# A change to a kernel

A Trainium2 kernel in Tile. Each change is traced through the code before it is run; then its result is given, and at the end why.

## The inputs

From the reference program:

~~~python
D_MODEL = 2048
BATCH = 1
SEQ = 256
DEPTH = 1
GRID_W = 64
MIX_W = D_MODEL
RWKV_W = MIX_W // 2
ATTN_W = MIX_W - RWKV_W
HEAD_DIM = 64
RWKV_HEADS = RWKV_W // HEAD_DIM
ATTN_Q_HEADS = ATTN_W // HEAD_DIM
ATTN_KV_HEADS = 4
KV_GROUPS = ATTN_Q_HEADS // ATTN_KV_HEADS
KV_W = ATTN_KV_HEADS * HEAD_DIM
DECAY_LORA = 96
AAA_LORA = 96
GATE_LORA = 256
GN_EPS = 64e-5
ROPE_THETA = 10000.0
ROPE_AXIS_DIM = HEAD_DIM // 2
Q_BLOCK = 128
NORM_EPS = 1e-6
PEER_HEADS = 8
PEER_KEY_DIM = 256
PEER_HALF = PEER_KEY_DIM // 2
N_KEYS = 128
N_EXPERTS = N_KEYS * N_KEYS
PEER_TOPK = 16
PEER_CHUNK = 128
RWKV_SPLITS = (RWKV_W, 2 * RWKV_W, 3 * RWKV_W,
               3 * RWKV_W + DECAY_LORA, 3 * RWKV_W + 2 * DECAY_LORA,
               3 * RWKV_W + 2 * DECAY_LORA + AAA_LORA, 3 * RWKV_W + 2 * DECAY_LORA + 2 * AAA_LORA)
RWKV_COLS = 3 * RWKV_W + 2 * DECAY_LORA + 2 * AAA_LORA + GATE_LORA
IN_SPLITS = (RWKV_COLS, RWKV_COLS + ATTN_W, RWKV_COLS + ATTN_W + KV_W)
def setup_inputs(seed: int = 0) -> dict:
    key = jax.random.key(seed)
    ks = jax.random.split(key, 32)
    L, D, C = DEPTH, D_MODEL, RWKV_W
    nrm = lambda k, shape, scale: jax.random.normal(k, shape, jnp.float32) * scale
    return {
        "x": nrm(ks[0], (BATCH, SEQ, D), 1.0),
        "w_in": nrm(ks[1], (L, D, IN_COLS), D ** -0.5),
        "mu_prev": jax.random.uniform(ks[2], (L, RWKV_COLS), jnp.float32, 0.0, 0.5),
        "mu_next": jax.random.uniform(ks[3], (L, RWKV_COLS), jnp.float32, 0.0, 0.5),
        "w0": jax.random.uniform(ks[4], (L, 2, C), jnp.float32, -6.0, -1.0),
        "w2": nrm(ks[5], (L, 2, DECAY_LORA, C), 0.5 * DECAY_LORA ** -0.5),
        "a0": nrm(ks[6], (L, 2, C), 0.1),
        "a2": nrm(ks[7], (L, 2, AAA_LORA, C), AAA_LORA ** -0.5),
        "g2": nrm(ks[8], (L, GATE_LORA, C), GATE_LORA ** -0.5),
        "k_k": 0.85 + nrm(ks[9], (L, C), 0.05),
        "k_a": 1.0 + nrm(ks[10], (L, C), 0.05),
        "r_k": nrm(ks[11], (L, RWKV_HEADS, HEAD_DIM), 0.1),
        "lnx_w": 1.0 + nrm(ks[12], (L, C), 0.02),
        "lnx_b": nrm(ks[13], (L, C), 0.01),
        "q_norm_w": 1.0 + nrm(ks[14], (L, HEAD_DIM), 0.02),
        "k_norm_w": 1.0 + nrm(ks[15], (L, HEAD_DIM), 0.02),
        "w_out": nrm(ks[16], (L, MIX_W, D), MIX_W ** -0.5),
        "norm1_w": 1.0 + nrm(ks[17], (L, D), 0.02),
        "norm2_w": 1.0 + nrm(ks[18], (L, D), 0.02),
        "w_pq": nrm(ks[19], (L, D, PEER_HEADS * PEER_KEY_DIM), D ** -0.5),
        "sub_keys": nrm(ks[20], (L, PEER_HEADS, 2, N_KEYS, PEER_HALF), PEER_HALF ** -0.5),
        "u_tab": nrm(ks[21], (L, N_EXPERTS, D), D ** -0.5),
        "v_tab": nrm(ks[22], (L, N_EXPERTS, D), 0.1),
        "normf_w": 1.0 + nrm(ks[23], (D,), 0.02),
    }
def setup_inputs(seed=0):
    import zlib
    import numpy as np
    out = dict(_drawn_inputs(seed))
    spreads = {}
    factors = {'w2': 5.91,
     'a0': 3.881,
     'k_k': 13.094,
     'k_a': 2.672,
     'lnx_w': 32.976,
     'lnx_b': 59.427,
     'q_norm_w': 8.0,
     'k_norm_w': 8.0,
     'norm1_w': 3.825,
     'norm2_w': 34.085,
     'normf_w': 8.29}
    for name, (base, spread) in spreads.items():
        noise = np.random.default_rng([zlib.crc32(name.encode()), seed]).standard_normal(out[name].shape)
        drawn = base * np.exp(spread * noise) if base else spread * noise
        out[name] = __import__('jax').numpy.asarray(drawn.astype(out[name].dtype))
    for name, factor in factors.items():
        out[name] = (out[name] * factor).astype(out[name].dtype)
    return out
~~~

## The kernel

This version passes the check below. Parts that the changes do not touch are left out, as marked.

~~~python
import math
import numpy as np
import concourse.bass as bass
import concourse.tile as tile
from concourse import mybir
F = mybir.dt.float32
R = mybir.dt.float32r
BF = mybir.dt.bfloat16
U32 = mybir.dt.uint32
I32 = mybir.dt.int32
AF = mybir.ActivationFunctionType
OP = mybir.AluOpType
AX = mybir.AxisListType
PSUM = bass.MemoryType.PSUM
DRAM = bass.MemoryType.DRAM
PRM = {}
_o = 0
for _n, _w in (("mp", 30), ("mn", 30), ("w0", 16), ("a0", 16), ("kk", 8), ("ka", 8), ("rk", 8),
               ("lw", 8), ("lb", 8), ("qn", 1), ("kn", 1), ("n1", 16), ("n2", 16)):
    PRM[_n] = (_o, _w)
    _o += _w
NPRM = _o
CST = {}
_o = 0
for _n, _w in (("ident", 128), ("ones", 128), ("bones", 128), ("ml", 64), ("mr", 64),
               ("md", 32), ("h01", 2), ("carry", 256), ("iota", 128)):
    CST[_n] = (_o, _w)
    _o += _w
NCST = _o
RAWB = 4
NSB = 26
AHEAD = 3
ROUTE = 21
IRATE = (3, 4)
STEP = 2000
EXPC = float(np.exp(-0.5))
def constants():
    c = np.zeros((128, NCST), np.float32)
    def put(n, v):
        o, w = CST[n]
        c[:, o:o + w] = v.reshape(128, w)
    p = np.arange(128)
    h, l = p // 64, p % 64
    j = np.arange(64)
    put("ident", np.eye(128))
    put("ones", np.ones((128, 128)))
    put("bones", (h[:, None] == h[None]).astype(float))
    put("ml", (l[:, None] < j[None]).astype(float))
    put("mr", (l[:, None] <= j[None]).astype(float))
    put("md", -(l[:, None] % 32 < np.arange(32)[None]).astype(float))
    put("h01", np.stack([l < 32, l >= 32], 1).astype(float))
    put("carry", np.tile((np.arange(256) % 64 != 0).astype(float), (128, 1)))
    rot = np.zeros((128, 128))
    for q in range(128):
        b = q % 32
        if b < 16:
            rot[q + 16, q] = -1.0
        else:
            rot[q - 16, q] = 1.0
    swp = np.zeros((128, 128))
    swp[p, (p + 64) % 128] = 1.0
    t = np.arange(256)
    inv = (np.float32(10000.0) ** (-np.arange(0, 32, 2, dtype=np.float32) / np.float32(32))).astype(np.float32)
    ang = np.zeros((128, 256), np.float32)
    for q in range(128):
        pos = (t // 64 if (q % 64) < 32 else t % 64).astype(np.float32)
        ang[q] = pos * inv[q % 16]
    put("iota", np.tile(np.arange(128.0), (128, 1)))
    return c, np.concatenate([rot, swp, np.cos(ang), np.sin(ang)], 1).astype(np.float32)
def layout(i):
# ... lines 71 to 84 left out
    def put(n, v):
        a, wd = PRM[n]
        prm[:v.shape[0], a:a + wd] = v
# ... lines 88 to 99 left out
    put("qn", np.tile(f("q_norm_w")[0], 2)[:, None])
    put("kn", np.tile(f("k_norm_w")[0], 2)[:, None])
# ... lines 102 to 106 left out
    o["l2"] = np.ascontiguousarray(l2.transpose(2, 1, 0, 3))
    o["g2"] = np.ascontiguousarray(f("g2")[0].reshape(2, 128, 4, 256).transpose(2, 1, 0, 3))
    o["wout"] = np.ascontiguousarray(f("w_out")[0].reshape(16, 128, 16, 128).transpose(2, 1, 0, 3))
    o["wpq"] = np.ascontiguousarray(f("w_pq")[0].reshape(16, 128, 16, 128).transpose(2, 1, 0, 3))
# ... lines 111 to 115 left out
class Counted:
    def __init__(self, engine):
        self.engine, self.n = engine, 0
    def __getattr__(self, name):
        f = getattr(self.engine, name)
        def run(*args, **kw):
            size = lambda x: math.prod(x.shape[1:]) if hasattr(x, "shape") else 0
            self.n += 60 + max(map(size, args[:2]))
            return f(*args, **kw)
        return run
def body(tc, a, out, dbg={}):
    nc = tc.nc
    V, S, G, T = Counted(nc.vector), nc.scalar, nc.gpsimd, nc.tensor
    open_pools = []
    def pool(name, bufs=1, space=None, side=None):
        kw = {k: v for k, v in (("space", space), ("side", side)) if v is not None}
        if space is None or space == PSUM:
            kw["reuse_waits"] = "tile"
        c = tc.tile_pool(name=name, bufs=bufs, **kw)
        p = c.__enter__()
        open_pools.append((p, c))
        return p
    def close(*ps_):
        for q in ps_:
            i = [x[0] for x in open_pools].index(q)
            open_pools.pop(i)[1].__exit__(None, None, None)
    def tap(name, t):
        if name in dbg:
            nc.sync.dma_start(dbg[name], t)
    def mm(o, l, r, start=True, stop=True):
        T.matmul(o, l, r, start=start, stop=stop, skip_group_check=True)
    def act(o, i, f=AF.Copy, **kw):
        S.activation(o, i, f, **kw)
    def tt(e, o, x, y, op):
        e.tensor_tensor(o, x, y, op=op)
    const = pool("const")
    cst = const.tile([128, NCST], F)
    prm = const.tile([128, NPRM], F)
    nc.sync.dma_start(prm, a["prm"])
    C = lambda n: cst[:, CST[n][0]:CST[n][0] + CST[n][1]]
    Pm = lambda n, j=0, w=1: prm[:, PRM[n][0] + j:PRM[n][0] + j + w]
    ident, ones, bones = C("ident"), C("ones"), C("bones")
    der = const.tile([128, 30 + 16 + 16 + 8 + 8], F)
# ... lines 159 to 170 left out
    rstdb = const.tile([128, 256], F)
    xtp = pool("xtp", side="right")
    def hole(k, shape, dt=F):
        return (xtp if k < 4 else ldp).tile(shape, dt, name=f"h{k}")
    yp = pool("yp", side="right")
    sgl = yp.tile([128, 2, 256], F)
    def mm3(ps, sH, sL, mH, mL, start, stop):
        mm(ps, sH, mH, start, False)
        mm(ps, sH, mL, False, False)
        mm(ps, sL, mH, False, stop)
    def rsqrt(pool_, o, x, n, scale, add, guard=None):
        w = pool_.tile([128, 4, n], F, name=f"rs{n}")
# ... lines 183 to 187 left out
        for it in range(3):
            tt(V, q, y, y, OP.mult)
            tt(V, q, q, h, OP.mult)
            V.scalar_tensor_tensor(o if it == 2 else y, q, 1.5, y, op0=OP.add, op1=OP.mult)
        if guard is not None:
            V.tensor_scalar(o, o, guard, None, op0=OP.min)
    def spread(p, s):
        for b in range(2):
            T.transpose(p[:, b * 128:(b + 1) * 128], s[:, b], ident)
    pp = pool("pp", 2, PSUM)
    ps = pool("ps", 1, PSUM)
    NB = {"pr": 2, "pt": 1, "pc": 3}
    def bank(tag="pr"):
        return ps.tile([128, 512], F, name=tag, bufs=NB[tag])
    def pj(w=256):
        return pp.tile([128, w], F, name="pj")
    two = lambda p: p.rearrange("p (a b) -> p a b", a=2)
    stp = pool("st2")
    todo, raws, hl = [], {}, {}
    at_ = {"load": 0, "split": 0, "use": 0}
    def load_piece():
        i = at_["load"]
        raws[i] = stp.tile([128, 8, 128], F, name="raw", bufs=RAWB)
        todo[i][0](raws[i])
        at_["load"] += 1
    def split_piece():
        i = at_["split"]
        raw = raws.pop(i)
        H = stp.tile([128, 8, 128], R, name="wH", bufs=AHEAD + 1)
        L = stp.tile([128, 8, 128], R, name="wL", bufs=AHEAD + 1)
        act(H, raw)
        tt(todo[i][2], L, raw, H.bitcast(F), OP.subtract)
        hl[i] = (H, L)
        at_["split"] += 1
    def go():
        i = at_["use"]
        while at_["load"] < min(len(todo), i + AHEAD + RAWB):
            if at_["load"] >= at_["split"] + RAWB:
                split_piece()
            load_piece()
        while at_["split"] < min(len(todo), i + AHEAD + 1):
            split_piece()
        todo[i][1](*hl.pop(i))
        at_["use"] += 1
    def from_rows(src):
        return lambda raw: nc.sync.dma_start(raw, src)
    tasks = []
    def step():
        V.n = 0
        for t in list(tasks):
            tasks.remove(t)
            if next(t, StopIteration) is not StopIteration:
                tasks.append(t)
            if V.n >= STEP:
                break
    xp, done, zs, sgl_, tl_ = {}, set(), {}, [], []
    def x_block(n, c, evict):
        def use(H, L):
            if c == 0:
                xp[n] = bank()[:, :256] if n == 24 else pj()
            for k in range(8):
                mm3(xp[n], H[:, k], L[:, k], xS[:, c + k, 0], xS[:, c + k, 1], c + k == 0, c + k == 15)
            if c:
                tasks.append(evict(n, xp.pop(n)))
        return from_rows(a["win"][n, :, c:c + 8, :]), use, V
    def shift(n, p, zs):
        z = pools.get("at2", wk).tile([128, 256], F, name="z", bufs=2)
        tt(V, z, p, rstdb, OP.mult)
        act(zs, z, AF.Identity, scale=c0[:, n:n + 1])
        yield
        V.scalar_tensor_tensor(zs[:, 1:], z[:, :-1], Pm("mp", n), zs[:, 1:], op0=OP.mult, op1=OP.add)
        V.scalar_tensor_tensor(zs[:, :-1], z[:, 1:], Pm("mn", n), zs[:, :-1], op0=OP.mult, op1=OP.add)
    def ev_lora(n, p):
        if n == 24:
            tl_.append(wk.tile([128, 4, 256], F, name="tl"))
        t = tl_[0][:, n - 24] if n < 28 else sgl[:, n - 28]
        yield from shift(n, p, t)
        yield
        if n < 26:
            act(t, t, AF.Tanh)
        if n == 27:
            done.add("tl")
        elif n > 27:
            act(t, t, AF.Tanh, scale=0.5)
            G.tensor_scalar(t, t, 0.5, 0.5, op0=OP.mult, op1=OP.add)
            done.add(n)
    def ev_unit(n, p):
        nm, u, i = "rkv"[n // 8], n % 8 // 2, n % 2
        if i == 0:
            zs[nm, u] = wk.tile([128, 2, 256], F, name="z" + nm, bufs=2)
        yield from shift(n, p, zs[nm, u][:, i])
        done.add((n,))
    def ev_attn(n, p):
        g = (n - 30) // 2
        if g not in zA:
            zA[g] = (at if g in (0, 4) else pools["at2"]).tile([128, 2, 256], F, name=f"zA{g}")
        tt(V, zA[g][:, n % 2], p, rstdb, OP.mult)
        done.add((n,))
        yield
    pv2, vA, zA, pools = [], [], {}, {}
    def v_piece(c):
        def use(H, L):
            if c == 0:
                pv2.extend(pj() for _ in range(2))
                vA.append(at.tile([128, 2, 256], F, name="vA"))
            H, L = (t.rearrange("p (a b) n -> p a (b n)", b=2) for t in (H, L))
            for k in range(4):
                kk_ = 4 * c + k
                for b in range(2):
                    s = slice(b * 128, (b + 1) * 128)
                    mm3(pv2[b], xS[:, kk_, 0, s], xS[:, kk_, 1, s], H[:, k], L[:, k], kk_ == 0, kk_ == 15)
            if c == 3:
                for b in range(2):
                    act(vA[0][:, b], pv2[b], AF.Identity, scale=rstd[:, b])
                done.add("V")
        return (lambda raw: nc.sync.dma_start(raw.rearrange("p (a b) n -> p a (b n)", b=2),
                                              a["wv"][:, 4 * c:4 * c + 4, :])), use, V
    def out_attn(n):
        def use(H, L):
            p = pj()
            for k in range(8):
                mm3(p, H[:, k], L[:, k], yS[0][:, 8 + k, 0], yS[0][:, 8 + k, 1], k == 0, k == 7)
            tasks.append(add_out([(n, p)]))
        return from_rows(a["wout"][n, :, 8:16, :]), use, V
    def add_out(ps_):
        for n, p in ps_:
            tt(V, x2(n), p, x2(n), OP.add)
        yield
    def two_rows(m, c):
        def load(raw):
            nc.sync.dma_start(raw.rearrange("p (n k) m -> p n k m", n=2),
                              a["wout"][2 * m:2 * m + 2, :, c:c + 4, :].rearrange("n p k m -> p n k m"))
        return load
    def out_scan(m):
        def use(H, L):
            o = []
            for i in range(2):
                p = pj()
                for k in range(4):
                    mm3(p, H[:, 4 * i + k], L[:, 4 * i + k], yS[0][:, k, 0], yS[0][:, k, 1], k == 0, k == 3)
                o.append((2 * m + i, p))
            tasks.append(add_out(o))
        return two_rows(m, 0), use, V
    sqs = {}
    def square_sum(n):
        for b in range(2):
            mm(pss[:, b:b + 1], sqs[n][:, b * 128:(b + 1) * 128], ones[:, 0:1], n + b == 3, n == 15)
    def late(m):
        def use(H, L):
            for i in range(2):
                n = 2 * m + i
                p = bank()[:, :256] if n % 2 else pj()
                for k in range(4):
                    mm3(p, H[:, 4 * i + k], L[:, 4 * i + k], yS[0][:, 4 + k, 0], yS[0][:, 4 + k, 1], k == 0, k == 3)
                if n:
                    rest(n - 1)
                tt(V, x2(n), p, x2(n), OP.add)
                act(hh[:, n, 0], x2(n), AF.Copy, scale=Pm("n2", n))
                if n % 4 == 0:
                    sq[0] = s2p.tile([128, 4, 256], F, name="sq", bufs=2)
                act(sq[0][:, n % 4], x2(n), AF.Square)
        return two_rows(m, 4), use, V
    def rest(n):
        V.scalar_tensor_tensor(hh[:, n, 1], x2(n), Pm("n2", n), hh[:, n, 0].bitcast(F), op0=OP.mult, op1=OP.subtract)
        if n % 4 == 3:
            sqs[n] = s2p.tile([128, 256], F, name="sm", bufs=2)
            V.tensor_reduce(sqs[n], sq[0].rearrange("p k t -> p t k"), axis=AX.X, op=OP.add)
    sq = [None]
    LOW = -3.4e38
    qs, qp = {}, {}
    def wide(p, H, L, c):
        for k in range(8):
            mm(p, H[:, k], hh[:, c + k].rearrange("p x t -> p (x t)"), c + k == 0, False)
            mm(p[:, 0:256], L[:, k], hh[:, c + k, 0], False, c + k == 15)
    def query(n, c):
        def use(H, L):
            if c == 0:
                qp[n] = bank() if n % 2 else pj(512)
            wide(qp[n], H, L, c)
            if c:
                p = qp.pop(n)
                qs[n] = s2p.tile([128, 256], F, name="q", bufs=3)
                act(qs[n], p[:, 256:512])
                tt(V, qs[n], p[:, 0:256], qs[n], OP.add)
        return from_rows(a["wpq"][n, :, c:c + 8, :]), use, G
    def top16(vo, io, x, w):
        V.max(vo[:, 0:8], x)
        V.max_index(io[:, 0:8], vo[:, 0:8], x)
        V.match_replace(w, vo[:, 0:8], x, LOW)
        V.max(vo[:, 8:16], w)
        V.max_index(io[:, 8:16], vo[:, 8:16], w)
    scs = {}
    def scores_of(n):
        p = bank("pc").rearrange("p (a b) -> p a b", b=128)
        for b in range(2):
            mm(p[:, b], qs[n][:, b * 128:(b + 1) * 128], skT[:, n])
        scs[n] = skp.tile([128, 2, 128], F, name="sc", bufs=2)
        for b in range(2):
            act(scs[n][:, b], p[:, b], AF.Copy, scale=rstd2[:, b])
    def search(n, b):
        w = skp.tile([128, 128], F, name="mr", bufs=2)
        top16(val[:, b, n], idx[:, b, n], scs[n][:, b], w)
    SX, sp = [], []
    Sb, upp = {}, {}
    def up(i, j, c, eng):
        def use(H, L):
            if c == 0:
                upp[i, j] = bank() if j else pj(512)
            p = upp[i, j]
            wide(p, H, L, c)
            if c:
                if not j:
                    Sb[i] = SX[0][:, i % NSB] if i % NSB < 16 else sp[0].tile([128, 2, 256], F, name="S")
                act(Sb[i][:, j], p[:, 256:512])
                tt(V, Sb[i][:, j], p[:, 0:256], Sb[i][:, j], OP.add)
        return from_rows(a["u"][2 * i + j, :, c:c + 8, :]), use, eng
    pd = {}
    def down(g, dc, e0, eng):
        last = g == 15 and dc == 3
        def part(b, e0, H, L):
            aH, aL = aHL[g]
            t = slice(b * 128, (b + 1) * 128)
            for e in range(2):
                mm3(pd[0][b], aH[:, e0 + e, t], aL[:, e0 + e, t], H[:, e], L[:, e], e0 + e == 0, e0 + e == 7)
        def use(H, L):
            H, L = (t.rearrange("p (e a) b -> p e (a b)", e=2) for t in (H, L))
            if e0 == 0:
                pd[0] = [bank("pc") for _ in range(2)]
            if last and e0 == 4:
                pd[1] = H, L
                return
            for b in range(2):
                if last and e0 == 6:
                    part(b, 4, *pd[1])
                part(b, e0, H, L)
                if e0 == 6:
                    o = acc[:, b, dc * 512:(dc + 1) * 512]
                    tt(V, o, pd[0][b], o, OP.add)
                    if g == 15:
                        finish(b, dc, o)
        return from_rows(a["v"][g, dc, :, e0:e0 + 2].rearrange("p e (a b) -> p (e a) b", a=4)), use, eng
    blocks = [(8, ev_unit), (9, ev_unit)] + [(n, ev_lora) for n in range(24, 28)]
    for u in range(4):
        blocks += [(b + 2 * u + i, ev_unit) for b in (8, 0, 16)[u == 0:] for i in range(2)]
    blocks += [(n, ev_attn) for n in (38, 39, 30, 31)]
    todo += [x_block(n, c, ev) for n, ev in blocks for c in (0, 8)]
    todo += [v_piece(c) for c in range(4)]
    NQ = len(todo)
    todo += [x_block(n, c, ev_attn) for n in range(32, 38) for c in (0, 8)]
    todo += [x_block(n, c, ev_lora) for n in (28, 29) for c in (0, 8)]
    NX = len(todo)
    todo += [out_attn(n) for n in range(16)]
    NA = len(todo)
    todo += [out_scan(m) for m in range(8)]
    NO = len(todo)
    todo += [late(m) for m in range(8)]
    todo += [query(n, c) for n in range(16) for c in (0, 8)]
    ups = [(i, j, c) for i in range(64) for j in range(2) for c in (0, 8)]
    eng_of = lambda: V if len(todo) % 3 == 0 else G
    for r, (i, j, c) in enumerate(ups[:4 * NSB]):
        todo.append(up(i, j, c, V if 9 <= r < ROUTE + 68 else G))
    for g in range(16):
        for dc in range(4):
            for e0 in range(0, 8, 2):
                todo.append(down(g, dc, e0, eng_of()))
        for x in ups[4 * NSB + 16 * g:4 * NSB + 16 * g + 16]:
            todo.append(up(*x, eng_of()))
    order = tc.manual_schedule(engines={mybir.EngineType.PE, mybir.EngineType.Activation, mybir.EngineType.DVE,
                                        mybir.EngineType.Pool, mybir.EngineType.SP})
    order.__enter__()
    xS = actp.tile([128, 16, 2, 256], R, name="xy")
    yB = pool("yB")
    yb = yB.tile([128, 8, 256], F, name="yb")
    pro = pool("pro", side="right")
    xrs = [pro.tile([128, 4, 256], F, name=f"xr{c}") for c in range(4)]
    def tokens(c):
        for k in range(4):
            n = 4 * c + k
            act(xS[:, n, 0], xrs[c][:, k], AF.Copy, scale=Pm("n1", n))
            V.scalar_tensor_tensor(xS[:, n, 1], xrs[c][:, k], Pm("n1", n), xS[:, n, 0].bitcast(F),
                                   op0=OP.mult, op1=OP.subtract)
    def squares(c):
        sq = pro.tile([128, 4, 256], F, name="xq", bufs=2)
        act(sq, xrs[c], AF.Square)
        sm = pro.tile([128, 256], F, name="xs", bufs=4)
        V.tensor_reduce(sm, sq.rearrange("p k t -> p t k"), axis=AX.X, op=OP.add)
        return sm
    nc.sync.dma_start(xrs[0], a["xT"][:, 0:4, :])
    load_piece()
    for c in range(1, 4):
# ... lines 478 to 487 left out
    rstd = const.tile([128, 2, 1], F)
    dr = pool("dr", 1, DRAM)
    wk = pool("wk", 1)
# ... lines 491 to 509 left out
    at = pool("at", side="right")
    go()
    step()
    def headsum(pl, sq, s1, scale, add, guard=None, bt="pr"):
        p = bank(bt)[:, :8].rearrange("p (b i h) -> p b i h", b=2, i=2)
        for b in range(2):
            for i in range(2):
                mm(p[:, b, i], sq[:, i, b * 128:(b + 1) * 128], bones[:, 0:128:64], b + i == 0, True)
        rsqrt(pl, s1, p.rearrange("p b i h -> p (b i h)"), 8, scale, add, guard)
    def headspread(s2, s1, bt="pr"):
        p = two(bank(bt))
        for i in range(2):
            for b in range(2):
                T.transpose(p[:, i, b * 128:(b + 1) * 128],
                            s2[:, 4 * b + 2 * i:4 * b + 2 * i + 2].rearrange("p h n -> p (h n)"), ident)
        return p
    def widen(pl, s1, name, bufs=1):
        s2 = pl.tile([128, 8, 64], F, name=name, bufs=bufs)
        act(s2, s1[:, :, None].to_broadcast([128, 8, 64]))
        return s2
    D2 = [dr.tile([4, 128, 4, 8, 64], F, name=f"D{u}") for u in range(4)]
    DV = [dr.tile([4, 128, 4, 64], F, name=f"V{u}") for u in range(4)]
    own = [slice(0, 64), slice(64, 128)]
    oth = own[::-1]
    Ptp = [wk.tile([128, 4, 65], F, name=f"Pt{i}") for i in range(2)]
    for i in range(2):
        V.memset(Ptp[i][:, :, 0:1], 1.0)
    def rev(t, d):
        return t[:, ::-1] if d else t
    c4 = lambda t: t.rearrange("p (c n) -> p c n", n=64)
    bc4 = lambda n, s: C(n)[s, None, :].to_broadcast([C(n)[s].shape[0], 4, C(n).shape[1]])
    ALL = slice(0, 128)
    tri, pcs, kks, ksums, los = {}, {}, {}, {}, {}
    def heads_of(u):
        if u % 2 == 0:
            k = u // 2
            tri[k] = (ldp.tile([128, 32, 32], F, name="L21", bufs=2), ldp.tile([128, 32, 32], F, name="Ld"))
            pcs[k] = ldp.tile([128, 2, 4, 4], F, name="Pc", bufs=2)
        zk = zs["k", u]
        kk = kks[u] = wk.tile([128, 2, 256], F, name="kk", bufs=2)
        kq = ksums[u] = wk.tile([128, 2, 256], F, name="ks", bufs=2)
# ... lines 551 to 554 left out
        s1 = wk.tile([128, 8], F, name="s1")
        headsum(wk, kq, s1, 1.0, 0.0, 1e12)
        yield
        s2 = kq.rearrange("p i t -> p (i t)").rearrange("p (g n) -> p g n", n=64)
# ... lines 559 to 562 left out
    def all_heads():
        for u in range(4):
            while not ((9 + 2 * u,) in done and (u < 2 or ("P", u - 2) in done)):
                yield
            yield from heads_of(u)
            yield
    def operands(u, i, d):
# ... lines 570 to 572 left out
        tile_ = lambda shape, n: wk.tile(shape, F, name=f"{n}{i}")
# ... lines 574 to 602 left out
        AK = tile_([128, 4, 3, 64], "AK")
# ... lines 604 to 652 left out
        D = D2[u][:, :, ch].rearrange("c p x n -> p c x n")
# ... lines 654 to 659 left out
    def operand_tasks():
        last = {}
        for u in range(4):
            while not (("head", u) in done and "tl" in done):
                yield
            for d in range(2):
                los[u, d] = wk.tile([96, 2, 256], F, name=f"lo{d}")
# ... lines 667 to 711 left out
    def merge(k):
        L21 = tri[k][0]
        T1, T2 = inv[k]
        for j, u in enumerate((2 * k, 2 * k + 1)):
            TT = hole(2, [128, 16, 64])
# ... lines 717 to 738 left out
            for ch in range(4):
                nc.sync.dma_start(D2[u][:, :, ch, 7].rearrange("c p n -> p c n"), TT[:, 4 * ch:4 * ch + 4])
            yield
        done.add(("M", k))
    def inverses():
        for k in range(2):
            while fin.get(2 * k + 1, 0) < 4:
                yield
            rate = IRATE[k]
            for n, _ in enumerate(inverse(k)):
                if n % rate == rate - 1:
                    yield
            yield
            yield from merge(k)
    rope = at.tile([128, 768], F, name="rope")
    nc.sync.dma_start(rope, a["rope"])
    RP = {"rot": rope[:, 0:128], "swp": rope[:, 128:256], "cos": rope[:, 256:512], "sin": rope[:, 512:768]}
    kW = at.tile([128, 2, 256], F, name="kW")
    c2 = lambda n: RP[n][:, None, :].to_broadcast([128, 2, 256])
    def qk_block(n, w):
        z = zA[n]
        q = at.tile([128, 2, 256], F, name="aq")
# ... lines 761 to 763 left out
        s1 = at.tile([128, 8], F, name="s1")
        headsum(at, q, s1, 1.0 / 64, 1e-6)
        yield
        s2 = widen(at, s1, "aq")
        yield
        tt(V, z, z, headspread(s2, s1), OP.mult)
        yield
        p = bank()
        mm(p, RP["rot"], z)
        q = at.tile([128, 2, 256], F, name="aq")
# ... lines 774 to 778 left out
    def all_qk():
        while not {(38,), (39,)} <= done:
            yield
        yield from qk_block(4, Pm("kn"))
        p = bank()
        mm(p, RP["swp"], zA[4])
        act(kW, two(p))
        yield
        for g in range(4):
            while not {(30 + 2 * g,), (31 + 2 * g,)} <= done:
                yield
            yield from qk_block(g, Pm("qn"))
            done.add(("qk", g))
    pes, pts, sms_, pys = {}, {}, {}, {}
    def scores(e):
        at2 = pools["at2"]
        g, hq = divmod(e, 4)
        i, h = divmod(hq, 2)
        s = slice(64 * h, 64 * h + 64)
        kt = (zA[4] if g % 2 == h else kW)[s, g // 2]
        if hq == 0:
            sms_[g] = at2.tile([128, 2, 4], F, name="sm", bufs=2)
# ... lines 801 to 803 left out
        mx = at2.tile([128, 2], F, name="mx", bufs=2)
        V.tensor_reduce(mx, p, axis=AX.X, op=OP.max)
        V.tensor_scalar(mx, mx, -0.125, None, op0=OP.mult)
        pes[e] = at2.tile([128, 2, 256], F, name="pe", bufs=2)
# ... lines 808 to 810 left out
    def turned(e):
        p = two(bank())
        pe = pes.pop(e)
        for sb in range(2):
            for b in range(2):
                T.transpose(p[:, sb, b * 128:(b + 1) * 128], pe[:, b, sb * 128:(sb + 1) * 128], ident)
        pts[e] = pools["at2"].tile([128, 2, 256], F, name="pt", bufs=2)
        act(pts[e], p)
    def values(e):
        g, hq = divmod(e, 4)
        if hq == 0:
            pys[g] = bank("pt").rearrange("p (b a n) -> p b a n", a=4, n=64)
        py, pt = pys[g], pts.pop(e)
        for b in range(2):
            for sb in range(2):
                mm(py[:, b, hq], pt[:, sb, b * 128:(b + 1) * 128], vA[0][:, sb, g * 64:(g + 1) * 64],
                   sb == 0, sb == 1)
        if hq == 3:
            yA[g] = zA[g].rearrange("p b (a n) -> p b a n", n=64)
            V.reciprocal(sms_[g], sms_[g])
            tt(V, yA[g], py, sms_[g][:, :, :, None].to_broadcast([128, 2, 4, 64]), OP.mult)
    yA = {}
    def attend():
        while not ("at2" in pools and "V" in done and ("qk", 0) in done):
            yield
        for e in range(18):
# ... lines 837 to 841 left out
            if e < 16:
                while ("qk", g) not in done:
                    yield
                scores(e)
            yield
    def attended():
        for g in range(4):
            while not (g in yA and yS):
                yield
            y = yA[g].rearrange("p b a n -> p b (a n)")
# ... lines 852 to 856 left out
            act(yS[0][:, s, 0], p)
            tt(V, yS[0][:, s, 1], p, yS[0][:, s, 0].bitcast(F), OP.subtract)
            yield
        done.add("A")
    QD = nc.scalar
    heads8 = [(j, ch, h) for j in range(2) for ch in range(4) for h in range(2)]
    p8 = lambda: bank("pc").rearrange("p (j c n) -> p j c n", j=2, c=4)
    def chunk_load(us, c):
        PK = [pools["ck"].tile([128, 4, 8, 64], F, name="PK", bufs=4) for _ in us]
        VV = pools["ck"].tile([128, 2, 4, 2, 64], F, name="VV", bufs=2)
        for j, u in enumerate(us):
            QD.dma_start(PK[j], D2[u][c])
            for h in range(2):
                QD.dma_start(VV[oth[h], j, :, h], DV[u][(c + h) % 4, oth[h]])
        return PK, VV
    first = {}
    def chain(k):
        us, Pc = (2 * k, 2 * k + 1), pcs[k]
        rwc = pools["rwc"]
        heads = heads8
        y = ldp.tile([128, 32, 32], F, name="L21", bufs=2)
        y = y.rearrange("p (j i a) b -> p j i (a b)", j=2, i=2).rearrange("p j i (c n) -> p j i c n", n=64)
        N = None
        nxt = first.pop(k) if k in first else chunk_load(us, 0)
        yield
        for c in range(4):
            PK, VV = nxt
            if c < 3:
                nxt = chunk_load(us, c + 1)
            elif k == 0 and ("M", 1) in done:
                first[1] = chunk_load((2, 3), 0)
            pX = p8()
            for j, ch, h in heads:
                r = ALL if c else oth[h]
                mm(pX[own[h], j, ch], PK[j][r, ch, h], VV[r, j, ch, h])
            X = rwc.tile([128, 2, 4, 64], F, name="X")
            act(X, pX)
            yield
            pY = p8()
            if c:
                for j, ch, h in heads:
                    mm(pY[own[h], j, ch], N[own[h], j, ch], PK[j][own[h], ch, 6], j + ch == 0, False)
            pU = p8()
            for j, ch, h in heads:
# ... lines 901 to 904 left out
            if c < 3:
# ... lines 906 to 908 left out
                N2 = rwc.tile([128, 2, 4, 64], F, name="N", bufs=2)
                pcb = Pc[:, :, :, c:c + 1].to_broadcast([128, 2, 4, 64])
                if c:
                    tt(V, N2, pN, N, OP.add)
                tt(V, N2, N2 if c else pN, pcb, OP.mult)
                N = N2
                for h in range(2):
                    V.tensor_copy(nxt[1][own[h], :, :, h], N[own[h]])
            for j, ch, h in heads:
                mm(pY[own[h], j, ch], VV[:, j, ch, h], PK[j][:, ch, 2 + h], not c, True)
            yf, yw = y[:, :, :, c], y[:, :, :, 3 - c, ::-1]
            if c < 2:
                act(yf, pY[:, :, 0:2])
                act(yw, pY[:, :, 2:4])
            else:
                tt(V, yf, pY[:, :, 0:2], yf, OP.add)
                tt(V, yw, pY[:, :, 2:4], yw, OP.add)
            yield
        es = [epilogue(u, y[:, j].rearrange("p a c n -> p a (c n)")) for j, u in enumerate(us)]
        for _ in es[0]:
            next(es[1], None)
            yield
        for _ in es[1]:
            pass
        done.add(("C", k))
    def epilogue(u, y):
        rwc = pools["rwc"]
        j_ = u % 2
        g2 = rwc.tile([128, 2, 256], F, name=f"g2{j_}")
        nc.sync.dma_start(g2, a["g2"][u])
        p = bank("pc")
        mm(p, bones, y)
        V.scalar_tensor_tensor(y, two(p), -1.0 / 64, y, op0=OP.mult, op1=OP.add)
        q = rwc.tile([128, 2, 256], F, name="N", bufs=2)
        act(q, y, AF.Square)
        yield
        s1 = rwc.tile([128, 8], F, name=f"s1{j_}")
        headsum(rwc, q, s1, 1.0 / 64, 64e-5, bt="pc")
        s2 = widen(rwc, s1, "N", 2)
        yield
        tt(V, y, y, headspread(s2, s1, bt="pc"), OP.mult)
        for i in range(2):
            j = 2 * u + i
            act(y[:, i], y[:, i], AF.Identity, scale=Pm("lw", j), bias=Pm("lb", j))
        while not (yS and {28, 29} <= done):
            yield
        p = bank("pc")
        for i in range(2):
            for k in range(2):
                mm(p[:, i * 256:(i + 1) * 256], g2[:, k, i * 128:(i + 1) * 128], sgl[:, k], k == 0, k == 1)
        gt = rwc.tile([128, 2, 256], F, name=f"g2{j_}")
        act(gt, two(p))
        yield
        tt(V, y, y, yb[:, 2 * u:2 * u + 2], OP.add)
        tt(V, y, y, gt, OP.mult)
        s = slice(2 * u, 2 * u + 2)
        act(yS[0][:, s, 0], y)
        tt(V, yS[0][:, s, 1], y, yS[0][:, s, 0].bitcast(F), OP.subtract)
    def chains():
        for k in range(2):
            while not (("M", k) in done and "ck" in pools):
                yield
            yield from chain(k)
    x2T = []
    x2 = lambda n: x2T[n // 4][:, n % 4]
    yS = []
    def reorder():
        while ("P", 3) not in done:
            yield
        close(wk)
        pools["at2"] = pool("at2", side="right")
        pools["rwc"] = pool("rwc", 1)
        pools["ck"] = pool("ck")
        while ("M", 1) not in done:
            yield
        for k in range(4):
            x2T.append(hole(k, [128, 4, 256]))
            nc.sync.dma_start(x2T[k], a["xT"][:, 4 * k:4 * k + 4])
    tasks += [all_heads(), operand_tasks(), bonuses(), inverses(), reorder(), all_qk(), attend(), attended(), chains()]
    slots = 0
    while at_["use"] < NO or ("C", 1) not in done:
        i = at_["use"]
        ok = i < NO
        if i == NX and not yS:
            yS.append(actp.tile([128, 16, 2, 256], R, name="xy"))
        if NX <= i < NA:
            ok = "A" in done and bool(x2T)
        elif NA <= i < NO:
            ok = ("C", 0) in done
        for u in range(2, 4):
            if 8 + 12 * u < i < NX and ("P", u - 2) not in done:
                ok = False
        if NQ < i < NX and "at2" not in pools:
            ok = False
        slots += 1
        if "at2" in pools and i < NX and slots % 2:
            ok = False
        if ok:
            go()
        step()
    close(pools["ck"], pools["rwc"], pools["at2"], at, ldp, yB)
    close(yp)
    accp = pool("accp", side="right")
    hhp = pool("hhp", side="right")
    hh = hhp.tile([128, 16, 2, 256], R, name="hh")
    tk = pool("tk", side="right")
    skp = pool("skp", side="right")
    s2p = pool("s2p", side="right")
    pss = bank("pc")
    skT = skp.tile([128, 16, 128], F, name="skT")
    val = tk.tile([128, 2, 16, 16], F, name="val")
    idx = tk.tile([128, 2, 16, 16], U32, name="idx")
    for m in range(8):
        go()
        if m in (4, 6):
            square_sum(2 * m - 5)
    nc.sync.dma_start(skT, a["sk"])
    rstd2 = const.tile([128, 2, 1], F)
    rb2 = const.tile([128, 256], F, name="rstdb")
    cds, heads = {}, []
    best = tk.tile([128, 2, 8, 16], F, name="best")
    bix = tk.tile([128, 2, 8, 16], U32, name="bix")
    def sums(h, b):
        v, w = val[:, b, 2 * h], val[:, b, 2 * h + 1]
        cd = cds[h, b] = tk.tile([128, 80], F, name="cd", bufs=3)
        act(cd[:, 0:16], w, AF.Identity, bias=v[:, 0:1])
        for i in range(1, 8):
            act(cd[:, 8 + 8 * i:16 + 8 * i], w[:, 0:8], AF.Identity, bias=v[:, i:i + 1])
        act(cd[:, 72:80], v[:, 8:16], AF.Identity, bias=w[:, 0:1])
    def second():
        for h, b in list(cds):
            w = tk.tile([128, 80], F, name="mr2", bufs=2)
            top16(best[:, b, h], bix[:, b, h], cds.pop((h, b)), w)
        if heads:
            sums(*heads.pop(0))
    def find(n, b):
        search(n, b)
        if n % 2:
            heads.append((n // 2, b))
    for n in range(16):
        go()
        second()
        if n == 0:
            rest(15)
            square_sum(11)
        if n > 2:
            find(n - 3, 1)
        go()
        second()
        if n == 0:
            square_sum(15)
            rsqrt(s2p, rstd2[:, :, 0], pss[:, 0:2], 2, 1.0 / 2048, 1e-6)
        if n == 2:
            psb = bank("pc")[:, :256]
            spread(psb, rstd2.to_broadcast([128, 2, 128]))
            act(rb2, psb)
        if n > 1:
            scores_of(n - 2)
            find(n - 2, 0)
    hk = accp.tile([128, 3, 256], F, name="hk")
    ees = [tk.tile([128, 3, 128], F, name="ee", bufs=2) for _ in range(2)]
    acc = accp.tile([128, 2, 2048], F, name="acc")
    SX.append(actp.tile([128, 16, 2, 256], F, name="xy"))
    def turn(b, c):
        p = bank("pc")
        for j in range(4):
            T.transpose(p[:, j * 128:(j + 1) * 128], x2T[c][:, j, b * 128:(b + 1) * 128], ident)
        act(acc[:, b, c * 512:(c + 1) * 512], p)
    def route(b):
        gt = ees[b][:, 2].rearrange("p (h k) -> p h k", h=8)
        tt(V, gt, best[:, b], best[:, b, :, 0:1].to_broadcast([128, 8, 16]), OP.subtract)
        act(gt, gt, AF.Exp)
        yield
        gs = tk.tile([128, 8], F, name="gs")
        V.tensor_reduce(gs, gt, axis=AX.X, op=OP.add)
        V.reciprocal(gs, gs)
        tt(V, gt, gt, gs[:, :, None].to_broadcast([128, 8, 16]), OP.mult)
        yield
        bx = bix[:, b].rearrange("p h k -> p (h k)")
        row, col = (tk.tile([128, 128], U32, name=n) for n in ("row", "col"))
        V.tensor_scalar(row, bx, 3, None, op0=OP.logical_shift_right)
        V.tensor_scalar(col, bx, 7, None, op0=OP.bitwise_and)
        mx, i0, g8 = (tk.tile([128, 128], F, name=n) for n in ("mx", "i0", "g8"))
# ... lines 1092 to 1096 left out
        ix = [tk.tile([128, 8, 16], BF, name=f"ix{x}") for x in range(2)]
        flat = lambda t: t.rearrange("p h k -> p (h k)")
        tt(V, flat(ix[0]), i0, mx, OP.add)
        tt(V, g8, g8, mx, OP.subtract)
        yield
        tt(V, flat(ix[1]), col, g8, OP.add)
        ee = ees[b]
        yield
        for x in range(2):
            oh = tk.tile([128, 8, 16, 16], BF, name="oh", bufs=2)
            tt(V, oh, ix[x][:, :, None, :].to_broadcast([128, 8, 16, 16]),
               rows[:, None].to_broadcast([128, 8, 16, 16]), OP.is_equal)
            yield
            tt(V, oh, oh, exs[b, x], OP.mult)
# ... lines 1111 to 1116 left out
    def numbers(b, x):
        exs[b, x] = tk.tile([128, 8, 16, 16], BF, name="ex", bufs=2)
        act(exs[b, x], idx[:, b].rearrange("p (h x) k -> p h x k", x=2)[:, :, x, :, None].to_broadcast([128, 8, 16, 16]))
    def route_end(b):
        p = bank("pc").rearrange("p (a b) -> p a b", b=128)
        for x in range(3):
            T.transpose(p[:, x], ees[b][:, x], ident)
        act(hk[:, :, b * 128:(b + 1) * 128], p[:, 0:3])
    rows = tk.tile([128, 16, 16], BF, name="rows")
    act(rows, C("iota")[:, 0:16, None].to_broadcast([128, 16, 16]))
    shift = tk.tile([128, 3], F, name="shift")
    for i, v in enumerate((-72.0, -1.0, 8.0)):
        G.memset(shift[:, i:i + 1], v)
    def both():
        for b in range(2):
            yield from route(b)
    parts = both()
    for r in range(ROUTE):
        go()
        second()
        if r == 0:
            find(13, 1)
            scores_of(14)
        elif r < 3:
            find(14, r - 1)
            if r == 1:
                scores_of(15)
        elif r < 5:
            find(15, r - 3)
        elif r < 7:
            numbers(0, r - 5)
        else:
            for _ in range(1 + (r % 2 or r > 15)):
                next(parts, 0)
            if r in (12, 14):
                numbers(1, r // 2 - 6)
        if r > 4 and r % 2 == 0:
            turn((r - 6) // 8, (r - 6) % 8 // 2)
        if r == 15:
# ... lines 1156 to 1166 left out
    gd = gdr.tile([16, 128, 128, 16], F, name="gd")
    oo, gcs = {}, {}
    def hot(x):
        o1 = gp.tile([128, 4, 128], F, name="o1", bufs=3)
        o2 = gp.tile([128, 4, 128], F, name="o2", bufs=3)
        tt(V, o1, C("iota")[:, None, :].to_broadcast([128, 4, 128]),
           hk[:, 0, 4 * x:4 * x + 4, None].to_broadcast([128, 4, 128]), OP.is_equal)
        for j in range(4):
            V.tensor_scalar(o2[:, j], C("iota"), hk[:, 1, 4 * x + j:4 * x + j + 1], hk[:, 2, 4 * x + j:4 * x + j + 1],
                            op0=OP.is_equal, op1=OP.mult)
        oo[x] = o1, o2
    def gate(x):
        c, q = divmod(x, 4)
        if q == 0:
            gcs[c] = gp.tile([128, 128, 16], F, name="gc", bufs=2)
        o1, o2 = oo.pop(x)
        p = bank("pc").rearrange("p (a b) -> p a b", b=128)
        for j in range(4):
            mm(p[:, j], o1[:, j], o2[:, j])
        act(gcs[c][:, :, 4 * q:4 * q + 4].rearrange("p e t -> p t e"), p)
        if q == 3:
            nc.sync.dma_start(gd[c], gcs.pop(c))
# ... lines 1189 to 1198 left out
    ss = fp.tile([128, 2, 4], F, name="ss")
    nfb = []
    gs, aHL = {}, {}
    def finish(b, c, o):
        fq = sp[0].tile([128, 512], F, name="S")
# ... lines 1204 to 1207 left out
        fo = sp[0].tile([128, 512], F, name="S")
        tt(V, fo, o, nfb[c], OP.mult)
        rf = fp.tile([128, 1], F, name=f"rf{b}")
# ... lines 1211 to 1216 left out
    def gate_load(g):
        gs[g] = [hole(2 * (g % 2) + k, [128, 8, 8, 16]) for k in range(2)]
        for k in range(2):
            nc.sync.dma_start(gs[g][k], gd[8 * k:8 * k + 8, :, 8 * g:8 * g + 8, :].rearrange("c p e t -> p c e t"))
    def norm(g, q):
        tt(V, Sb[4 * g + q], Sb[4 * g + q], rb2[:, None].to_broadcast([128, 2, 256]), OP.mult)
    def gelu(g, q):
        act(Sb[4 * g + q], Sb[4 * g + q], AF.Gelu)
    def weigh(g, q):
        s = Sb[4 * g + q]
        for k in range(2):
            sv = s[:, :, k * 128:(k + 1) * 128].rearrange("p j (c t) -> p j c t", t=16)
            tt(V, sv, sv, gs[g][k][:, :, 2 * q:2 * q + 2].rearrange("p c j t -> p j c t"), OP.mult)
    def round_(g, q):
        if q == 0:
            aHL[g] = [ep.tile([128, 8, 256], R, name=n, bufs=2) for n in ("aH", "aL")]
        act(aHL[g][0][:, 2 * q:2 * q + 2], Sb[4 * g + q])
    def remain(g, q):
        aH, aL = aHL[g]
        tt(V, aL[:, 2 * q:2 * q + 2], Sb.pop(4 * g + q), aH[:, 2 * q:2 * q + 2].bitcast(F), OP.subtract)
# ... lines 1237 to 1269 left out
    for g in range(16):
        nxt = ready(g + 1) if g < 15 else iter(())
# ... lines 1272 to 1283 left out
        if g == 10:
            for c in range(4):
                nfb.append(sp[0].tile([128, 512], F, name="S"))
# ... lines 1287 to 1290 left out
def kernel(**inputs):
    import concourse.bacc as bacc
    from concourse.bass_utils import run_bass_kernel_spmd
    arrays = layout(inputs)
    nc = bacc.Bacc("TRN2", target_bir_lowering=False, num_devices=1)
    aps = {n: nc.dram_tensor(n, v.shape, mybir.dt.from_np(v.dtype), kind="ExternalInput").ap()
           for n, v in arrays.items()}
    out = nc.dram_tensor("out", (256, 2048), F, kind="ExternalOutput").ap()
    with tile.TileContext(nc, schedule_with_timeline_sim=True) as tc:
        body(tc, aps, out)
    r = run_bass_kernel_spmd(nc, [arrays], core_ids=[0])
    return r.results[0]["out"].reshape(1, 256, 2048)
~~~

## The check

Each version is built for the chip and then run in the instruction-level simulator with its race detector on. The run must end, and the outputs must be finite and agree with the reference within bounds. A version can fail by a data race, a semaphore race, a deadlock, NaN or inf, wrong values, a read of memory that it has not written, or a refusal by the build. The simulator fills memory that was never written with NaN and refuses most reads of bytes that still belong to an earlier tile. Tile gives a tile its slot at its first write; tiles of one tag take their slots in the order in which the code first writes them, while other ready work may be reordered; a deadlock over slots is found when the kernel is built. The race detector takes semaphore waits and drains, with what follows from them, as order. Queue order serves between TensorE's matmuls and transposes, except in the row-tile case below; on another engine it does not order a compute instruction's write after an earlier compute instruction's read, whatever the distance. It also counts as data races, when nothing orders them, two engines on one PSUM bank and 32-partition quadrant, reads included; two matmuls from different row tiles of one tiling mode into one bank and quadrant; and two Pool instructions in which different Q7 cores both read or both write the same 16 partitions, the cores being counted from each operand's start partition. A wait on an engine's compute instruction covers its earlier compute instructions. Most reads of SBUF or PSUM bytes last written under another tensor's name are refused, padding included.

## Change 1, to the kernel above

~~~diff
--- before.py
+++ after.py
@@ -204,37 +204,55 @@
     two = lambda p: p.rearrange("p (a b) -> p a b", a=2)
     stp = pool("st2")
     todo, raws, hl = [], {}, {}
-    at_ = {"load": 0, "split": 0, "use": 0}
+    at_ = {"load": 0, "split": 0, "rest": 0, "use": 0}
     def load_piece():
         i = at_["load"]
         raws[i] = stp.tile([128, 8, 128], F, name="raw", bufs=RAWB)
         todo[i][0](raws[i])
         at_["load"] += 1
-    def split_piece():
+    def round_piece():
         i = at_["split"]
-        raw = raws.pop(i)
         H = stp.tile([128, 8, 128], R, name="wH", bufs=AHEAD + 1)
         L = stp.tile([128, 8, 128], R, name="wL", bufs=AHEAD + 1)
-        act(H, raw)
-        tt(todo[i][2], L, raw, H.bitcast(F), OP.subtract)
+        act(H, raws[i])
         hl[i] = (H, L)
         at_["split"] += 1
-    def go():
+    def rest_pieces():
+        while at_["rest"] < at_["split"]:
+            i = at_["rest"]
+            H, L = hl[i]
+            tt(todo[i][2], L, raws.pop(i), H.bitcast(F), OP.subtract)
+            at_["rest"] += 1
+    def split_piece():
+        round_piece()
+        rest_pieces()
+    def go(late=False):
         i = at_["use"]
         while at_["load"] < min(len(todo), i + AHEAD + RAWB):
             if at_["load"] >= at_["split"] + RAWB:
                 split_piece()
             load_piece()
         while at_["split"] < min(len(todo), i + AHEAD + 1):
-            split_piece()
+            round_piece()
+        if not late:
+            rest_pieces()
         todo[i][1](*hl.pop(i))
         at_["use"] += 1
     def from_rows(src):
         return lambda raw: nc.sync.dma_start(raw, src)
-    tasks = []
-    def step():
+    tasks, ends = [], []
+    def step(late=False):
+        now = list(ends)
+        ends.clear()
+        if late:
+            go(True)
         V.n = 0
+        for t in now:
+            next(t)
+        tasks.extend(now)
         for t in list(tasks):
+            if t in now:
+                continue
             tasks.remove(t)
             if next(t, StopIteration) is not StopIteration:
                 tasks.append(t)
@@ -248,7 +266,7 @@
             for k in range(8):
                 mm3(xp[n], H[:, k], L[:, k], xS[:, c + k, 0], xS[:, c + k, 1], c + k == 0, c + k == 15)
             if c:
-                tasks.append(evict(n, xp.pop(n)))
+                ends.append(evict(n, xp.pop(n)))
         return from_rows(a["win"][n, :, c:c + 8, :]), use, V
     def shift(n, p, zs):
         z = pools.get("at2", wk).tile([128, 256], F, name="z", bufs=2)
@@ -307,7 +325,7 @@
             p = pj()
             for k in range(8):
                 mm3(p, H[:, k], L[:, k], yS[0][:, 8 + k, 0], yS[0][:, 8 + k, 1], k == 0, k == 7)
-            tasks.append(add_out([(n, p)]))
+            ends.append(add_out([(n, p)]))
         return from_rows(a["wout"][n, :, 8:16, :]), use, V
     def add_out(ps_):
         for n, p in ps_:
@@ -326,7 +344,7 @@
                 for k in range(4):
                     mm3(p, H[:, 4 * i + k], L[:, 4 * i + k], yS[0][:, k, 0], yS[0][:, k, 1], k == 0, k == 3)
                 o.append((2 * m + i, p))
-            tasks.append(add_out(o))
+            ends.append(add_out(o))
         return two_rows(m, 0), use, V
     sqs = {}
     def square_sum(n):
@@ -1003,9 +1021,8 @@
         slots += 1
         if "at2" in pools and i < NX and slots % 2:
             ok = False
-        if ok:
-            go()
-        step()
+        step(ok)
+        rest_pieces()
     close(pools["ck"], pools["rwc"], pools["at2"], at, ldp, yB)
     close(yp)
     accp = pool("accp", side="right")
~~~

### Trace

1. Hunks in order.
   - `split_piece` is divided: `round_piece` allocates `wH`/`wL` and does the ScalarE copy. `rest_pieces` does the subtraction into `L` and pops `raws`, under a new counter `at_["rest"]`.
   - `go(late)` rounds, skips the subtraction when `late`, then runs the matmuls.
   - `step(late)` copies and clears `ends`, runs `go(True)`, advances the copied generators once, then runs `tasks` within STEP.
   - `x_block`, `out_attn` and `out_scan` append their eviction to `ends` instead of `tasks`. These evictions read PSUM tag `pj` (2 slots; block 24 uses a bank).
   - The main loop calls `step(ok)` and `rest_pieces()` in place of `go()`/`step()`.

2. Are `raw` slots overwritten before the moved subtraction? In steady state, `go` for piece i starts with split = rest = i+3 and load = i+6. It loads piece i+6 into the slot of piece i+2 (4 slots). The subtraction of i+2 was already issued, because `rest_pieces()` closes every loop trip. Then piece i+3 is rounded and its subtraction comes after the tasks, before the next `go` loads i+7 into its slot. The branch `load >= split + RAWB` calls `split_piece`, which drains the rests too. This closes.

3. Does any matmul read `L` before it is written? `use(i)` pops `hl[i]`; rest is i+3 on entry, above i. For the last pieces split is bounded by `len(todo)` and stays above i. In the first `go()` before the loop, `late` is False, so all pieces 0 to 3 are finished before use. `rest_pieces` indexes `hl[i]` only for pieces not yet popped. The first writes of `wL` stay in piece order. Its previous holder, piece i-1 for new piece i+3, was consumed a trip earlier.

4. Does the first `next` of each eviction read its PSUM tile? `shift` does `tt(V, z, p, rstdb, OP.mult)` before its first `yield`, and `ev_lora` and `ev_unit` reach it at once. `ev_attn` and `add_out` read before their `yield`. Every generator has at least one yield, so bare `next(t)` cannot raise. `if t in now: continue` keeps it from being advanced twice, and the generator then sits in `tasks`.

5. Can `pj` lock up? For `x_block`: trip A finishes block n, trip B starts n+1 in the other slot and then evicts n, trip D takes the slot of n. Two live tiles, two slots. `out_attn` alternates the same way.
   `out_scan` takes two `pj` per piece. Trip A: piece m fills both. Trip B: `go` for m+1 wants a slot before the adds of m are written down. `v_piece(0)` likewise wants both slots while block 31 waits.
   Is that a cycle? TensorE waits for the DVE read of the old tile. That read depends only on matmuls already queued, and DVE items ahead of it (chains, the rests) depend on PE work earlier than m+1. The late `go` puts no DVE subtraction in front of it. PE waits on DVE, DVE on nothing newer, so the printed dependencies contain no cycle. A stricter allocator order would be builder behaviour.

6. Is every `ends` entry drained? `now = list(ends)` is taken before `go(True)`, so an eviction made in a trip is run only by the next `step`. The main loop is the place where the last ones are made:
   `while at_["use"] < NO or ("C", 1) not in done:`
   The last `out_scan`, m = 7, appends `add_out` for blocks 14 and 15 in the trip where use becomes NO. If `("C", 1)` is already done by the end of that trip, the loop exits with `ends` non-empty. What follows is `close(...)`, then `go()` for `late`; `go` never touches `ends`, and no printed later code calls `step`. Then blocks 14 and 15 never receive `tt(V, x2(n), p, x2(n), OP.add)`. Before the change the append went to `tasks`, and `step()` in the same trip could run it.

7. Which finishes first, `chain(1)` or piece NO-1? Run it by hand.
   Before `at2` exists, `NQ < i < NX` blocks, so at most NQ+1 pieces are used when `reorder` opens it. NX - NQ is 12 + 4 = 16, so at least 15 pieces remain, at every other trip: about 30 trips to NX.
   `yS` is made only at i == NX. The epilogue of chain 0 waits for `yS` and {28, 29}, so it can end a few trips after that if its chunks are through. Then `out_attn` needs 16 trips (more if "A" or `x2T` is not ready), and `out_scan` 8. The last piece lands at about trip 54 or later.
   Chain 1 printed yields: one at the start, two per chunk for 4 chunks, three in the paired epilogues, about 12; a left-out yield per chunk would make it 16. Started near trip 33, it ends near 45 to 49. The STEP break can postpone chains while `inverses` and `attend` compete, but after these end few tasks are left.

8. Test other timings. If M1 is late, `x2T` also waits for it (`reorder` fills it after `("M", 1)`), so `out_attn` and chain 1 start together: 24 trips against 12 to 16, and C1 is again first. Only if C0 comes roughly ten or more trips after `out_attn` starts does C1 outlast the last piece, and a further step drains `ends`. Parts of `chain`, `attend` and `inverse` are left out, so the exact count is not fixed.

9. What would the loss do? `late` computes `x2(n)` from x, the attention part and chunks 4 to 7 of `yS`; for n = 14, 15 the product with chunks 0 to 3 is absent. With `lnx_w` scaled by 32.976 and `lnx_b` by 59.427 that part is large. It reaches 256 of 2048 residual columns and the second norm. The two `pj` tiles are merely written and unread, and their release follows the matmuls, so nothing stalls. All values remain finite.

10. Other accesses: the deferred subtraction keeps its engines and operands (`todo[i][2]`, SBUF only). `add_out` stays on VectorE, which may read one PSUM input, as the Trainium skill's PSUM page allows. Tile supplies the waits for both moved accesses.

11. Weighing: rounding and slot handling close, and the `out_scan` slot pattern shows no cycle. The remaining fault is the undrained `ends` at loop exit. By the trip count it is likely, though left-out yields could let chain 1 finish last and save it. The forecast is wrong, finite values; a refusal over `pj` slots is a smaller possibility.

Verdict before the run: it gives wrong values (chance of passing: 35 in 100).

### Result

The version deadlocked.

~~~text
DeadlockException: Deadlock detected!
Tile z_410 (needed by I-411, InstTensorTensor from kernel.py::124) is waiting for a slot of tag 'z' (without tag= or offset=, a tile's tag is its name) of pool 'wk' (bufs=2); all of that tag's slots are held by z_366, z_369.
Tile raw_473 (needed by I-474, InstDMACopy from kernel.py::242) is waiting for a slot of tag 'raw' (without tag= or offset=, a tile's tag is its name) of pool 'st2' (bufs=4); all of that tag's slots are held by raw_277, raw_330, raw_379, raw_432.
If the tiles on a line above must be live at the same time, raise bufs= for their tag or give some of them another tag.
  line 1316, in kernel: with tile.TileContext(nc, schedule_with_timeline_sim=True) as tc:
~~~

## Trying a fix

The first line is the fault. Each `shift` first-writes a `z`, yields, and only its next resume queues the two VectorE reads that free it. `z_366` and `z_369` lie three numbers apart (tile, multiply, copy), so two evictions started in one `step`, likely blocks 8 and 9. In the next `step` the change runs `next(t)` for `now` before `tasks`. The multiply `I-411` into `z_410` therefore precedes, on VectorE, the reads that free both slots of `wk`. `raw_473` is the queue behind it. `STEP` could starve those reads in later trips too. The repair here finishes started evictions before starting new ones; a third slot alone, with the `STEP` break kept, would not bound how many are started. Step 6 names a second slip, mended here too: `ends` may be non-empty at loop exit.

~~~diff
--- before.py
+++ after.py
@@ -241,5 +241,5 @@
     def from_rows(src):
         return lambda raw: nc.sync.dma_start(raw, src)
-    tasks, ends = [], []
+    tasks, ends, begun = [], [], []
     def step(late=False):
         now = list(ends)
@@ -248,10 +248,11 @@
             go(True)
         V.n = 0
+        for t in begun:
+            for _ in t:
+                pass
+        begun[:] = now
         for t in now:
             next(t)
-        tasks.extend(now)
         for t in list(tasks):
-            if t in now:
-                continue
             tasks.remove(t)
             if next(t, StopIteration) is not StopIteration:
@@ -1005,5 +1006,5 @@
     tasks += [all_heads(), operand_tasks(), bonuses(), inverses(), reorder(), all_qk(), attend(), attended(), chains()]
     slots = 0
-    while at_["use"] < NO or ("C", 1) not in done:
+    while at_["use"] < NO or ("C", 1) not in done or ends:
         i = at_["use"]
         ok = i < NO
~~~

Every eviction started in one step is finished before the next one writes a `z`, and the evidence shows at most two per step, which fits two slots. The extra loop condition gives the last `add_out` its trip. No space is added. Evictions now finish without the `STEP` break cutting them off, so done flags come earlier; the printed gates on `("P", u - 2)` should protect the shared tiles. Left-out task code and `pj` order remain the risk, but a pass is more likely. Chance of passing: 77 in 100.

The patched version passed the check.

The pass confirms that finishing `begun` before `now` cures the fault for the check; the patched version was not run on a chip. The late `go` and `ends` stay. It gives up the spreading of second parts over trips and their `STEP` limit. "the evidence shows at most two per step" is too strong: the message suggests one such pair, and left-out callers are unseen. `or ends` was not tested alone. Blocks 8 and 9 were a guess at left-out lines.

## Why change 1 failed

The deciding rule comes from the stated slot order and the message: a tile takes its slot at its first write, and under `tc.manual_schedule` an instruction that waits for a slot cannot be passed by the later ones of its engine that would free it.

In the kernel before the change, evictions shared the `tasks` queue, so parked second parts stood ahead of the next block's first part, and a `STEP` break left that order intact.

On a chip. The build stops while the instructions are being ordered, so no program exists and nothing reaches a chip.

The trace in hindsight. Step 4 states nothing false, but it missed the fault. It checked that each first `next` reads its PSUM tile, then stopped at "the generator then sits in `tasks`". No step visited `name="z", bufs=2`, although that first `next` also allocates a `z` whose last reads lie past the `yield`.

Step 5 counted only `pj` and claimed that PE waits on DVE, "DVE on nothing newer". VectorE here waited on its own later instructions. Step 11 consequently left a `z` deadlock out of its forecast.

The message says nothing about the undrained `ends` of step 6. The patched version cannot leave its loop with `ends` filled, because the condition has `or ends`; no run shows whether the loss would have occurred.

To carry over. When a generator's first part is moved ahead of a task queue, count every tile tag it allocates whose last reads follow a `yield`, and check that the older tiles' last reads are issued before a new tile outruns `bufs`.
